# A change to a kernel

A Trainium2 kernel in raw Bass. Each change is traced through the code before it is run; then its result is given, and at the end why.

## The inputs

From the reference program:

~~~python
D_MODEL = 1024
BATCH = 1
SEQ = 256
DEPTH = 2
DEC_BATCH = 1
DEC_SEQ = 64
PAST_LEN = 256
CHUNK = 64
D_PLE = 256
N_ATT = (DEPTH + 1) // 2
N_REC = DEPTH // 2
HEAD_DIM = 64
FOX_HEADS = 8
Q_BLOCK = 128
SWA_HEADS = 8
SWA_KV_HEADS = 2
SWA_GROUP = SWA_HEADS // SWA_KV_HEADS
WINDOW = 128
WINDOW_CHUNKS = WINDOW // CHUNK
ML_HEADS = 4
ML_QK = 128
ML_V = 256
D_FF = 4096
CONV_W = 3
EPS = 1e-6
NEG = -1e30
ATT_SIZES = (FOX_HEADS * HEAD_DIM, FOX_HEADS * HEAD_DIM, FOX_HEADS * HEAD_DIM, FOX_HEADS, SWA_HEADS * HEAD_DIM, SWA_KV_HEADS * HEAD_DIM, SWA_KV_HEADS * HEAD_DIM)
REC_SIZES = (ML_HEADS * ML_QK, ML_HEADS * ML_QK, ML_HEADS * ML_V, ML_HEADS, ML_HEADS, ML_HEADS * ML_V)
ATT_IN = 3 * FOX_HEADS * HEAD_DIM + FOX_HEADS + SWA_HEADS * HEAD_DIM + 2 * SWA_KV_HEADS * HEAD_DIM
REC_IN = 2 * ML_HEADS * ML_QK + 2 * ML_HEADS * ML_V + 2 * ML_HEADS
ATT_OUT = (FOX_HEADS + SWA_HEADS) * HEAD_DIM
REC_OUT = ML_HEADS * ML_V
~~~

The reference program's inputs, by name, type and shape:

~~~text
x_prompt: float32 [1, 256, 1024]
x_sample: float32 [1, 64, 1024]
p_prompt: float32 [2, 1, 256, 256]
p_sample: float32 [2, 1, 64, 256]
cache_fox_k: float32 [1, 1, 256, 8, 64]
cache_fox_v: float32 [1, 1, 256, 8, 64]
cache_fox_logf: float32 [1, 1, 256, 8]
cache_swa_k: float32 [1, 1, 128, 2, 64]
cache_swa_v: float32 [1, 1, 128, 2, 64]
state_mlstm_c: float32 [1, 1, 4, 128, 256]
state_mlstm_n: float32 [1, 1, 4, 128]
state_mlstm_m: float32 [1, 1, 4]
state_ffn_conv: float32 [2, 1, 2, 4096]
ln_mix_pre: float32 [2, 1024]
ln_mix_post: float32 [2, 1024]
ln_ffn_pre: float32 [2, 1024]
ln_ffn_post: float32 [2, 1024]
w_att_in: float32 [1, 1024, 2312]
fox_fb: float32 [1, 8]
swa_sink: float32 [1, 8]
w_att_out: float32 [1, 1024, 1024]
w_rec_in: float32 [1, 1024, 3080]
rec_ig_b: float32 [1, 4]
rec_fg_b: float32 [1, 4]
rec_norm: float32 [1, 1024]
w_rec_out: float32 [1, 1024, 1024]
w_ffn_up: float32 [2, 1024, 8192]
ffn_conv_w: float32 [2, 3, 4096]
ffn_conv_b: float32 [2, 4096]
w_ffn_down: float32 [2, 4096, 1024]
w_ple: float32 [2, 256, 1024]
w_ple_gate: float32 [2, 1024, 1024]
~~~

## The kernel

This version passes the check below. Parts that the changes do not touch are left out, as marked.

~~~python
from contextlib import ExitStack
import concourse.bass as bass
from concourse import mybir
ACT = mybir.ActivationFunctionType
ALU = mybir.AluOpType
F32 = mybir.dt.float32
F32R = mybir.dt.float32r
X = mybir.AxisListType.X
P = 128
D = 1024
KT = D // P
TP, TS = 256, 64
T = TP + TS
# ... lines 14 to 18 left out
MH, DK, DV = 4, 128, 256
EPS = 1e-6
# ... lines 21 to 26 stand in the diff
REC_COLS = [{"q": 0, "k": 512, "v": 1024, "og": 2056}[kind] + P * j for kind, j in REC_UNITS]
REC_AT = {unit: i for i, unit in enumerate(REC_UNITS)}
UNITS, at = {}, 0
# ... lines 30 to 103 left out
    banks, turn, last, previous = [], [0, 0], {}, []
# ... lines 105 to 112 left out
        last[b] = n
# ... lines 114 to 122 left out
def encoder_step(nc, I, O):
    ctx = ExitStack()
    with ctx:
# ... lines 126 to 128 left out
        def sem(name):
            if name not in made:
                made[name] = ctx.enter_context(nc.semaphore(name))
            return made[name]
# ... lines 133 to 142 left out
        def scratch(name, shape, dt=F32):
            n = 4
            for s in shape[1:]:
                n *= s
            a = cursor[0]
            cursor[0] += (n + 31) // 32 * 32
            assert cursor[0] <= scr1, (name, cursor[0] - scr1)
            return nc_at(name, shape, dt, offset=a)
        xtok = scratch("xtok", [P, 3, D])
        petok = scratch("petok", [P, 2, 3, 256])
# ... lines 153 to 159 left out
        S_sb = scratch("S_sb", [P, 2, 1088])
        kcdup = scratch("kcdup", [P, 2, P])
        PTs = scratch("PTs", [P, 384])
# ... lines 163 to 172 left out
        Stok = scratch("Stok", [P, 3, 256])
# ... lines 174 to 176 left out
        Vtok = scratch("Vtok", [P, 3, 512])
        Ktok = scratch("Ktok", [P, 3, 512])
# ... lines 179 to 197 left out
        Vaug = scratch("Vaug", [P, MH, 3, DV + 1])
        Kg = scratch("Kg", [P, MH, 3, P])
        Dm = scratch("Dm", [P, MH, 448])
        Pm = scratch("Pm", [P, 2, 448])
        MT = scratch("MT", [P, 448])
# ... lines 203 to 211 stand in the diff
        yf = {n: scratch("y_" + n, [P, 2, 3]) for n in ("den", "r", "ss", "v", "w", "f")}
        Cp = nc_at("Cp", [P, MH, DV + 1], F32, offset=base + FT * T * 4 + 24 * T * 4)
        xT = sb("xT", [P, KT, T])
        hH = sb("hH", [P, KT, T], F32R)
        hL = sb("hL", [P, KT, T], F32R)
        mix = sb("mix", [P, KT, T])
        sqb = sb("sqb", [P, KT, T])
# ... lines 219 to 232 left out
        PC = sb("PC", [P, 2, P])
# ... lines 234 to 241 left out
        ident = sb("ident", [P, P])
# ... lines 243 to 256 left out
        def gid(name, i=0):
            return GROUPS[name, i]
        def gbank(g):
            return bank[BANKS[g]]
        def done(g):
            return bank_done[BANKS[g]]
        READ = {}
        def read_by(name, signal, n, earlier=0):
# ... lines 265 to 295 left out
        for gi in range(len(GROUPS)):
# ... lines 297 to 303 left out
        def bank_full(eng, g, it=0):
# ... lines 305 to 313 left out
                eng.wait_ge(sem("sq"), 8 * NORMS[stage] + j + 1)
                if n:
                    eng.wait_ge(sem("sq_added"), added(stage, n))
                ops.tensor_tensor(sqb[:, base, :], sqb[:, base, :], sqb[:, j, :], ALU.add).then_inc(sem("sq_added"), 1)
# ... lines 318 to 322 left out
        def _(sp):
# ... lines 324 to 333 left out
            for l in range(2):
# ... lines 335 to 340 left out
                with sp.Fori(0, FT // 2) as it:
                    for s in range(4):
# ... lines 343 to 346 left out
                        dst = raw[:, u % R, :].rearrange("p (k c) -> p k c", k=KT)
                        sp.dma_start(dst, src).then_inc(raw_landed[u % R], 16)
                u0 = UNITS[f"down{l}"]
                with sp.Fori(0, KT) as it:
                    for s in range(4):
                        u = u0 + s
                        sp.wait_ge(lo_ready, it * 4 + (u - R + 1))
                        src = I["w_ffn_down"][l][s * D:(s + 1) * D, bass.ds(it * P, P)].rearrange("(k p) c -> p k c", p=P)
                        dst = raw[:, u % R, :].rearrange("p (k c) -> p k c", k=KT)
# ... lines 356 to 360 left out
            for half in range(2):
                c = y_columns(half)
                for t in range(3):
                    sp.wait_ge(sem("ytok"), 3 * half + t + 1)
                    dst = O["y_prompt"][0, t * P:t * P + P] if t < 2 else O["y_sample"][0]
# ... lines 366 to 372 left out
        def _(pool):
            g = nc.gpsimd
            ch = sem("const_step")
# ... lines 376 to 414 left out
            pool.dma_start(sinkb[:], I["swa_sink"][0:1, :].to_broadcast([P, NH])).then_inc(ld_band, 16)
            for l in range(2):
                pool.dma_start(petok[:, l, 0:2, :], I["p_prompt"][l, 0].rearrange("(t p) d -> p t d", p=P)).then_inc(ld_pe, 16)
                pool.dma_start(petok[0:TS, l, 2, :], I["p_sample"][l, 0]).then_inc(ld_pe, 16)
            for i, nm in enumerate(("w_att_in", "w_rec_in")):
                c = (1536, 2048)[i]
                pool.dma_start(wnr[:, i], I[nm][0][:, c:c + 8].rearrange("(k p) c -> p k c", p=P)).then_inc(sem("ld_narrow"), 16)
# ... lines 422 to 427 stand in the diff
            pool.dma_start(bcol[0:4, 2:3], I["rec_fg_b"].rearrange("a h -> h a"), allow_slow_non_contiguous=True).then_inc(sem("ld_bias"), 16)
# ... lines 429 to 432 left out
            for i, nm in enumerate(("ln_mix_pre", "ln_mix_post", "ln_ffn_pre", "ln_ffn_post")):
# ... lines 434 to 439 left out
            def store(dst, src, short_rows=False):
                pool.dma_start(dst, src, allow_slow_non_contiguous=short_rows).then_inc(st, 16)
                n_st[0] += 1
            for l in range(2):
                if l == 0:
                    def spread_queries(s):
# ... lines 446 to 448 left out
                        g.tensor_copy(QB[64:128, s, 64:128], mix[64:128, tile, TP:T]).then_inc(sem("queries"), 1)
                    pool.wait_ge(sem("in_read0"), 1)
                    for group in range(2):
                        for half in range(2):
                            g.tensor_copy(kdup[64 * half:64 * half + 64, group, :], kplain[64 * group:64 * group + 64, :]).then_inc(sem("keys_doubled"), 1)
# ... lines 454 to 456 left out
                    store(O["s_swa_k"][0, 0, 0:64].rearrange("p h d -> p (h d)"), kcs[64:128, :])
                    store(O["s_swa_v"][0, 0, 0:64].rearrange("p h d -> p (h d)"), vcs[64:128, :])
                    pool.wait_ge(sem("lf_tok"), 1)
                    store(O["p_fox_logf"][0, 0].rearrange("(t p) h -> p t h", p=P), lftok[:, 0:2, :])
                    store(O["s_fox_logf"][0, 0], lftok[0:TS, 2, :])
                    for s in range(5, 8):
# ... lines 463 to 471 stand in the diff
                    g.memset(wide[:].bitcast(F32), 0.0)
                    g.memset(selM[:].bitcast(F32), 0.0).then_inc(sem("M_zero"), 1)
                    pool.dma_start(C[:, :, 0:DV], I["state_mlstm_c"][0, 0].rearrange("h k v -> k h v")).then_inc(sem("ld_state"), 16)
                    pool.dma_start(C[:, :, DV:DV + 1], I["state_mlstm_n"][0, 0].rearrange("h (k a) -> k h a", a=1),
                                   allow_slow_non_contiguous=True).then_inc(sem("ld_state"), 16)
                    pool.dma_start(m0[:], I["state_mlstm_m"][0].to_broadcast([P, MH])).then_inc(sem("ld_state"), 16)
# ... lines 478 to 490 stand in the diff
                        if e[0] == "W":
# ... lines 492 to 494 left out
                            g.tensor_tensor(mix[:, h, TP:T], mix[:, h, TP:T], sdec[:, h, :], ALU.mult).then_inc(sem("q_scaled"), 1)
                        elif e[0] == "Y":
                            h = e[1]
                            pool.wait_ge(sem("Yvar"), h + 1)
                            g.tensor_tensor(yf["w"][:, h % 2, :], yf["v"][:, h % 2, :], cst[:, 2:5], ALU.pow).then_inc(sem("Yroot"), 1)
                    pool.wait_ge(sem("C_new"), MH)
# ... lines 501 to 509 left out
                inverse_rms(f"ffnpre{l}")
# ... lines 511 to 519 stand in the diff
                    store(O["p_ml_n"][0, 0].rearrange("h (k a) -> k h a", a=1), Cp[:, :, DV:DV + 1], True)
                def ffn_round(it):
                    for s in range(2):
                        pool.wait_ge(sem(f"gelu{l}"), it * 2 + (s + 1))
                        pool.wait_ge(sem(f"us{l}"), it * 2 + (s + 1))
                        g.tensor_tensor(fb[:, s, 0:TP], cv[:, s, 0:TP], us[:, s, 0:TP], ALU.mult)
                        g.tensor_tensor(fb[:, s, TP:T], cv[:, s, TP + 2:T + 2], us[:, s, TP:T], ALU.mult)
                        tail = gp[:, s, 192:324].rearrange("p (b r) -> p b r", b=2)[:, :, 64:66]
                        dst = cs[:, :, bass.ds(it * 2 + s, 1)].rearrange("p (b r) j -> p b (r j)", b=2)
                        g.tensor_copy(dst, tail).then_inc(sem(f"f{l}"), 1)
# ... lines 530 to 541 left out
        def _(pe):
            mmul = nc.tensor.matmul
            trans = nc.tensor.transpose
# ... lines 545 to 562 left out
                        pe.wait_ge(sem("sq"), 8 * NORMS[summed] + k - 1)
# ... lines 564 to 582 left out
            def stats(stage):
                base = ADDED[stage][0] - 1
                pe.wait_ge(sem("sq_added"), added(stage, len(ADDED[stage])))
                tile_sums(base, base == 0)
                pe.wait_ge(sem("sq"), 8 * NORMS[stage] + KT)
                tile_sums(KT - 1, False, True)
            def spread_rms(stage):
                for t, (t0, n) in enumerate(TOK):
                    pe.wait_ge(sem("diag"), 3 * NORMS[stage] + t + 1)
                    m = mmul(bank[5][:, t0:t0 + n], ones[:], diag[:, t, P - n:P], start=True, stop=True)
                m.then_inc(sem("rms_rows"), 1)
# ... lines 594 to 604 stand in the diff
                gi = gid("par", i)
                bank_free(pe, gi)
                trans(gbank(gi)[:, 0:n], rows[0:n, l, :], ident[0:n, 0:n]).then_inc(done(gi), 1)
            for i in range(WARM):
                mmul(bank[7][:, 0:P], ones[:], ident[:], start=True, stop=True)
            pe.wait_ge(sem("ld_x"), 48)
# ... lines 611 to 617 stand in the diff
                if j >= 3:
                    for i in range(3):
                        mmul(bank[7][:, 0:P], ones[:], ident[:], start=True, stop=True)
            def narrow(l):
# ... lines 622 to 627 left out
                weights = wide if l else wide0
# ... lines 629 to 648 left out
            def input_attention():
# ... lines 650 to 653 left out
                for name, i in attention_events():
# ... lines 655 to 662 left out
                    elif name == "pe":
                        if i == 0:
# ... lines 665 to 671 stand in the diff
                        narrow(0)
# ... lines 673 to 688 left out
            def turn_cache(j):
# ... lines 690 to 697 left out
                m.then_inc(done(gi), 1)
            def turn_forget():
# ... lines 700 to 704 left out
                for t in range(2):
                    m = trans(gbank(gi)[0:8, 64 + t * P:64 + (t + 1) * P], clf[:, t, :], ident[:])
                m.then_inc(done(gi), 1)
            def turn_tok(name, i):
                gi = gid(name, i)
# ... lines 710 to 717 stand in the diff
                if s:
# ... lines 719 to 734 left out
                if fox:
                    for t in range(2):
                        for half in range(2):
                            hf, h = 64 * half, 2 * p + half
# ... lines 739 to 742 left out
                for t in range(2):
                    for half in range(2):
                        hf = 64 * half
# ... lines 746 to 751 left out
                mmul(bank[6][:, w:w + TS], QB[:, s, :], k[:, TP:T], start=False, stop=True, skip_group_check=True).then_inc(sem("s_done"), 1)
            def turn_weights(s):
                b = s % 2
                for half in range(2):
                    gi = gid(("pt_e", "pt_o")[half], s)
                    bank_free(pe, gi)
                    pe.wait_ge(sem("p_ready"), 5 * s + 2 * half + 2)
                    for i, c in enumerate((0, P, 2 * P)):
                        m = trans(gbank(gi)[:, i * P:(i + 1) * P], S_sb[:, b, 384 * half + c:384 * half + c + P], ident[:])
                    m.then_inc(done(gi), 1)
                gi = gid("pt_s", s)
                bank_free(pe, gi)
                pe.wait_ge(sem("p_ready"), 5 * s + 5)
# ... lines 765 to 771 stand in the diff
                bank_free(pe, gi)
# ... lines 773 to 775 left out
                c = [(2 * p + half) * 64 if fox else P + (p // 2) * 64 for half in range(2)]
                V = Vtok if fox else Stok
                for t in range(2):
                    for half in range(2):
                        hf, W = 64 * half, (PTe, PTo)[half]
# ... lines 781 to 796 stand in the diff
                bank_free(pe, gi)
                pe.wait_ge(sem("Kg"), MH)
                pe.wait_ge(sem("vtok_read"), 8)
                for t in range(2):
                    m = mmul(gbank(gi)[:, 0:DV + 1], Kg[:, h, t, :], Vaug[:, h, t, :], start=t == 0, stop=t == 1)
                m.then_inc(done(gi), 1)
            def input_recurrent():
                for e in recurrent_events():
# ... lines 805 to 816 left out
                    elif name == "rows":
# ... lines 818 to 825 stand in the diff
                        gi = gid("spread", h)
# ... lines 827 to 833 stand in the diff
                        bank_free(pe, gi)
                        pe.wait_ge(sem("in_read1"), REC_AT["k", h] + 1)
# ... lines 836 to 849 stand in the diff
                        pe.wait_ge(sem("in_read1"), REC_AT["v", 2 * h + 1] + 1)
                        for i, tiles in enumerate(((0, 1), (2,))):
# ... lines 852 to 860 stand in the diff
                        b = h % 2
                        pe.wait_ge(sem("vtok_read"), 2 * h + 2)
                        pe.wait_ge(sem("M_init"), 1)
# ... lines 864 to 870 stand in the diff
                            if t == 2:
# ... lines 872 to 892 stand in the diff
                else:
# ... lines 894 to 901 left out
                if l == 1:
                    prompt_state(0)
                    pe.wait_ge(sem("C_new"), MH)
# ... lines 905 to 984 left out
        def _(act):
            A = nc.scalar.activation
# ... lines 987 to 989 left out
            def hi(u, it=None):
# ... lines 991 to 999 left out
                A(wh[:, u % R, :], raw[:, u % R, :], ACT.Copy).then_inc(hi_ready, 1)
            def prenorm(l, j, col):
                A(hH[:, j, :], xT[:, j, :], ACT.Copy, scale=NC[:, l, col + j:col + j + 1]).then_inc(sem("h_hi"), 1)
                A(sqb[:, j, :], xT[:, j, :], ACT.Square).then_inc(sem("sq"), 1)
            def tok_copy(name, i):
                gi = gid(name, i)
                b = gbank(gi)
# ... lines 1007 to 1014 stand in the diff
                    act.wait_ge(sem("s_moved"), 5 * s + i + 1)
                    A(S_sb[:, b, c:c + w], S_sb[:, b, c:c + w], ACT.Exp, scale=-1.0, bias=nmax[:, b, i:i + 1],
                      accum_out=aden[:, b, i:i + 1]).then_inc(sem("s_exp"), 1)
                if s < 4:
                    act.wait_ge(sem("sink_in"), s + 1)
                    A(es[:, b, :], dm[:, b, :], ACT.Exp).then_inc(sem("sink_exp"), 1)
            def pt_copy(s):
                gi = gid("pt_e", s)
                bank_full(act, gi)
                if s:
                    act.wait_ge(done(gid("o", s - 1)), s)
                A(PTe[:], gbank(gi)[:, 0:384], ACT.Copy).then_inc(sem("pt_e"), 1)
                gi = gid("pt_s", s)
# ... lines 1028 to 1034 stand in the diff
                A(OH[:, K_ORDER[s], :], gbank(gi)[:, 0:T], ACT.Copy).then_inc(sem("o_hi0"), 1)
            def input_attention():
                for j in range(KT):
                    act.wait_ge(sem("x_in"), j + 1)
                    if j == 0:
                        act.wait_ge(sem("par_in"), 1)
                    A(hH[:, j, :], xT[:, j, :], ACT.Copy, scale=NC[:, 0, 64 + j:65 + j]).then_inc(sem("h_hi"), 1)
# ... lines 1042 to 1044 left out
                for j in range(KT):
                    A(sqb[:, j, :], xT[:, j, :], ACT.Square).then_inc(sem("sq"), 1)
# ... lines 1047 to 1052 left out
                for r0 in range(0, P, 32):
                    ins = A(selR[r0:r0 + 8, :], ident[0:8, 0:8], ACT.Copy)
# ... lines 1055 to 1086 left out
            def input_recurrent():
                u0 = UNITS["in1"]
                act.wait_ge(sem("M_zero"), 1)
                for i, (part, c) in enumerate(((wnH, 0), (wnH, 4), (wnL, 0), (wnL, 4))):
                    ins = A(wide[:, :, 32 * i:32 * i + 4], part[:, :, c:c + 4].bitcast(F32), ACT.Copy)
# ... lines 1092 to 1094 left out
                for e in recurrent_events():
                    name, a = e[0], e[1:]
                    if name == "unit":
                        i = a[0]
                        hi(u0 + i + R)
                        if i == 3:
                            act.wait_ge(sem("lf_abs"), 2)
                            A(zl, zl, ACT.Exp, scale=-1.0).then_inc(sem("lf_exp"), 1)
                            act.wait_ge(sem("lf_exp"), 2)
                            A(zl, zl, ACT.Ln, bias=cst[0:4, 1:2]).then_inc(sem("lf_ln"), 1)
                        elif i == 4:
                            act.wait_ge(sem("mu_ready"), 1)
                            A(NM[0:4, :], mu, ACT.Copy, scale=-1.0).then_inc(sem("mu_hi"), 1)
# ... lines 1108 to 1110 left out
                            A(sig[:, j, :], sig[:, j, :], ACT.Sigmoid).then_inc(sem("og"), 1)
# ... lines 1112 to 1118 stand in the diff
                        for part, dst in ((32, zf), (96, zl), (64, zi)):
                            ins = A(dst, gbank(gi)[part:part + 4, 0:T], ACT.Copy)
                        ins.then_inc(sem("z_parts"), 1)
                    elif name == "spread":
# ... lines 1123 to 1125 left out
                        act.wait_ge(sem("rows_read"), 1)
# ... lines 1127 to 1134 stand in the diff
                        gi = gid("ktok", h)
# ... lines 1136 to 1143 stand in the diff
                        gi = gid("vtok", 2 * h)
                        bank_full(act, gi)
# ... lines 1146 to 1161 stand in the diff
                            act.wait_ge(sem("mo_f"), j + 1)
                            A(OH[:, j, :], obuf[:, v, :], ACT.Copy).then_inc(sem("o_hi1"), 1)
            hi(0)
            for l in range(2):
# ... lines 1166 to 1169 left out
                for i in range(8):
                    gi = gid(f"out{l}", i)
                    bank_full(act, gi)
                    A(sqb[:, i, :], gbank(gi)[:, 0:T], ACT.Square).then_inc(sem("sq"), 1)
                    A(mix[:, i, :], gbank(gi)[:, 0:T], ACT.Copy, scale=NC[:, l, 72 + i:73 + i]).then_inc(sem("mixed"), 1)
# ... lines 1175 to 1193 left out
                def ffn_round(it, first=False):
# ... lines 1195 to 1198 left out
                    for s in range(2):
# ... lines 1200 to 1203 left out
                        A(cv[:, s, :], gp[:, s, 2:T + 4], ACT.Identity, scale=PC[:, l, bass.ds(j + 64, 1)],
                          bias=PC[:, l, bass.ds(j + 96, 1)]).then_inc(sem(f"cv{l}"), 1)
# ... lines 1206 to 1220 left out
                            A(sqb[:, i, :], gbank(gi)[:, 0:T], ACT.Square).then_inc(sem("sq"), 1)
# ... lines 1222 to 1263 left out
        def _(dve):
# ... lines 1265 to 1305 left out
            def scaled(l, i, dst, rows=slice(0, P), factor=None, src_rows=None, last=True, name=None):
                sr = src_rows or rows
                src = gbank(gid(name or f"in{l}", i))[sr, 0:T]
                if factor is None:
                    ins = V.tensor_tensor(dst, src, rstd[sr, :], ALU.mult)
                else:
                    ins = V.scalar_tensor_tensor(out=dst, in0=src, scalar=factor, in1=rstd[sr, :], op0=ALU.mult, op1=ALU.mult)
# ... lines 1313 to 1341 left out
            def scores_moved(s):
# ... lines 1343 to 1349 left out
                for i, (bk, c0, c, w) in enumerate(pieces(s)):
                    if i % 2 == 0:
                        dve.wait_ge(sem("s_done"), 3 * s + i // 2 + 1)
                    V.tensor_tensor_reduce(out=S_sb[:, b, c:c + w], in0=bank[bk][:, c0:c0 + w], in1=masks[i], scale=-1.0,
                                           scalar=3e38 if fox else nsink5[:, s, i:i + 1], op0=ALU.add, op1=ALU.min,
                                           accum_out=nmax[:, b, i:i + 1]).then_inc(sem("s_moved"), 1)
# ... lines 1356 to 1358 left out
            def normalise(s):
# ... lines 1360 to 1367 left out
                for i, (_, _, c, w) in enumerate(pieces(s)):
                    V.tensor_scalar(S_sb[:, b, c:c + w], S_sb[:, b, c:c + w], ainv[:, b, i:i + 1], None, ALU.mult).then_inc(sem("p_ready"), 1)
            def pt_copy(s):
                gi = gid("pt_o", s)
                bank_full(dve, gi)
                if s:
                    dve.wait_ge(done(gid("o", s - 1)), s)
                V.tensor_copy(PTo[:], gbank(gi)[:, 0:384]).then_inc(sem("pt_o"), 1)
            def o_lo(s):
# ... lines 1377 to 1382 stand in the diff
                    n = (P, 96 + 8 * (i // 2))[i % 2]
                    V.tensor_copy((PC, NC)[i % 2][:, i // 2, 0:n], gbank(gid("par", i))[:, 0:n]).then_inc(sem("par_in"), 1)
                def x_in(j):
                    gi = gid("x", j)
                    bank_full(dve, gi)
                    V.tensor_copy(xT[:, j, :], gbank(gi)[:, 0:T]).then_inc(sem("x_in"), 1)
# ... lines 1389 to 1455 left out
            def cache_in(j):
# ... lines 1457 to 1465 left out
                for half in range(2):
                    src = sinkb[:].rearrange("p (a b) -> p a b", b=2)[:, :, half:half + 1]
                    rows = slice(64 * half, 64 * half + 64)
                    V.tensor_copy(sink5[:, :, 2 * half:2 * half + 1], src)
                    V.tensor_copy(sink5[:, :, 2 * half + 1:2 * half + 2], src)
                    ins = V.tensor_copy(sink5[rows, :, 4:5], src[rows])
# ... lines 1472 to 1503 left out
            def running_rows():
# ... lines 1505 to 1514 left out
                dve.wait_ge(sem("M_init"), 1)
                V.scalar_tensor_tensor(out=G[0:4, :], in0=zi, scalar=bcol[0:4, 1:2], in1=Brow, op0=ALU.add, op1=ALU.subtract).then_inc(step, 1)
                dve.wait_ge(step, 4)
                for c, n, first in ((0, TP, 0.0), (TP, TS, bcol[0:4, 3:4])):
                    ins = V.tensor_tensor_scan(out=mu[:, c:c + n], data0=one.to_broadcast([4, n]), data1=G[0:4, c:c + n], initial=first,
# ... lines 1520 to 1523 left out
            def input_recurrent():
                st = sem("y_step")
                ns = [0]
                def link(ins):
                    ns[0] += 1
                    ins.then_inc(st, 1)
                    dve.wait_ge(st, ns[0])
                u0 = UNITS["in1"]
                def in1_read(i):
                    bank_full(dve, gid("in1", i))
                    kind, j = REC_UNITS[i]
                    if kind == "k":
                        scaled(1, i, mix[:, 4 + j, :], factor=DK ** -0.5)
                    else:
                        scaled(1, i, {"q": mix, "v": sqb, "og": sig}[kind][:, j, :])
                def head_norm(h):
                    b = h % 2
# ... lines 1541 to 1554 stand in the diff
                    link(V.tensor_tensor(v, v, r, ALU.mult))
                    V.tensor_scalar(v, v, EPS, None, ALU.add).then_inc(sem("Yvar"), 1)
                def head_scale(h):
                    b = h % 2
                    r, f = yf["r"][:, b, :], yf["f"][:, b, :]
# ... lines 1560 to 1567 stand in the diff
                        i = a[0]
                        if i == 2:
# ... lines 1570 to 1579 left out
                        if i == 4:
                            dve.wait_ge(sem("mu_hi"), 1)
                            V.scalar_tensor_tensor(out=NM[32:36, :], in0=mu, scalar=-1.0, in1=NM[0:4, :].bitcast(F32),
                                                   op0=ALU.mult, op1=ALU.subtract).then_inc(sem("mu_split"), 1)
# ... lines 1584 to 1586 left out
                    elif name == "narrow":
                        gate_rows()
# ... lines 1589 to 1597 stand in the diff
                        bank_full(dve, gi)
                        V.tensor_tensor(Dm[:, h, 0:TP], gbank(gi)[:, 0:TP], MT[:, 0:TP], ALU.add)
                        V.tensor_tensor(Dm[:, h, TP:448], gbank(gi)[:, P:T], MT[:, TP:448], ALU.add).then_inc(sem("D_raw"), 1)
                    elif name == "W":
# ... lines 1602 to 1604 left out
                        if h >= 2:
# ... lines 1606 to 1612 stand in the diff
                        head_scale(a[0])
                    elif name == "Cs":
# ... lines 1615 to 1617 left out
                        V.scalar_tensor_tensor(out=C[:, h, :], in0=C[:, h, :], scalar=sdec[:, h, TS - 1:TS], in1=gbank(gi)[:, 0:DV + 1],
                                               op0=ALU.mult, op1=ALU.add).then_inc(sem("C_new"), 1)
# ... lines 1620 to 1718 left out
    arrays, ins = {}, {}
# ... lines 1720 to 1722 left out
        ins[name] = nc.dram_tensor(f"in_{name}", a.shape, F32, kind="ExternalInput").ap()
# ... lines 1724 to 1727 left out
~~~

## The check

Each version is built for the chip and then run in the instruction-level simulator with its race detector on. The run must end, and the outputs must be finite and agree with the reference within bounds. A version can fail by a data race, a semaphore race, a deadlock, NaN or inf, wrong values, a read of memory that it has not written, or a refusal by the build. The simulator fills memory that was never written with NaN and refuses most reads of bytes that still belong to an earlier tile. The race detector takes semaphore waits and drains, with what follows from them, as order. Queue order serves between TensorE's matmuls and transposes, except in the row-tile case below; on another engine it does not order a compute instruction's write after an earlier compute instruction's read, whatever the distance. It also counts as data races, when nothing orders them, two engines on one PSUM bank and 32-partition quadrant, reads included; two matmuls from different row tiles of one tiling mode into one bank and quadrant; and two Pool instructions in which different Q7 cores both read or both write the same 16 partitions, the cores being counted from each operand's start partition. A wait on an engine's compute instruction covers its earlier compute instructions. Most reads of SBUF or PSUM bytes last written under another tensor's name are refused, padding included.

## Change 1, to the kernel above

~~~diff
--- before.py
+++ after.py
@@ -21,6 +21,7 @@
 NEG = -1e30
 R = 4
 TOK = [(0, 128), (128, 128), (256, 64)]
+TURNED = [(slice(0, P), slice(0, P)), (slice(P, TP), slice(0, P)), (slice(T - P, T), slice(TS, P))]
 ATT_COLS = [2056, 2184] + [1544 + P * p for p in range(4)] + [512 * j + P * p for p in range(4) for j in range(3)]
 REC_UNITS = ([("q", h) for h in range(4)] + [("k", h) for h in range(4)] + [("v", j) for j in range(4)] + [("og", 0), ("og", 1), ("v", 4), ("v", 5)]
              + [("og", 2), ("og", 3), ("v", 6), ("v", 7)] + [("og", j) for j in range(4, 8)])
@@ -203,9 +204,9 @@
         C = scratch("C", [P, MH, DV + 1])
         Y = scratch("Y", [P, 2, 3, DV])
         wide = scratch("wide", [P, KT, 100], F32R)
-        NM = scratch("NM", [36, T], F32R)
-        selM = scratch("selM", [36, MH], F32R)
-        G = scratch("G", [36, T])
+        NM = scratch("NM", [P, T], F32R)
+        selM = scratch("selM", [P, MH], F32R)
+        G = scratch("G", [P, T])
         tokG = scratch("tokG", [P, 3, 36])
         sdec = scratch("sdec", [P, MH, TS])
         m0 = scratch("m0", [P, MH])
@@ -422,6 +423,8 @@
             pool.dma_start(prow[0:96, 0, :], I["ffn_conv_w"][0].rearrange("t (j c) -> (t j) c", c=P)).then_inc(par0, 16)
             pool.dma_start(prow[96:128, 0, :], I["ffn_conv_b"][0].rearrange("(j c) -> j c", c=P)).then_inc(par0, 16)
             inverse_rms("mixpre0")
+            pool.wait_ge(sem("x_in"), KT)
+            g.memset(PTs[0:TS, P:3 * P], 0.0).then_inc(sem("PT_zero"), 1)
             pool.dma_start(kcache[:], I["cache_fox_k"][0, 0].rearrange("(t p) h d -> p t (h d)", p=P)).then_inc(ld_cache, 16)
             pool.dma_start(bcol[:, 0:1], I["fox_fb"].rearrange("a h -> h a"), allow_slow_non_contiguous=True).then_inc(sem("ld_bias"), 16)
             pool.dma_start(bcol[0:4, 1:2], I["rec_ig_b"].rearrange("a h -> h a"), allow_slow_non_contiguous=True).then_inc(sem("ld_bias"), 16)
@@ -463,9 +466,9 @@
                         spread_queries(s)
                     pool.wait_ge(sem("vt_read"), 5)
                     store(O["p_fox_v"][0, 0].rearrange("(t p) h d -> p t (h d)", p=P), Vtok[:, 0:2, :])
-                    store(O["s_fox_v"][0, 0].rearrange("p h d -> p (h d)"), Vtok[0:TS, 2, :])
+                    store(O["s_fox_v"][0, 0].rearrange("p h d -> p (h d)"), Vtok[TS:P, 2, :])
                     store(O["p_swa_v"][0, 0].rearrange("p h d -> p (h d)"), Stok[:, 1, P:2 * P])
-                    store(O["s_swa_v"][0, 0, 64:128].rearrange("p h d -> p (h d)"), Stok[0:TS, 2, P:2 * P])
+                    store(O["s_swa_v"][0, 0, 64:128].rearrange("p h d -> p (h d)"), Stok[TS:P, 2, P:2 * P])
                 else:
                     signal, value = FULL[gid("down0", 7)]
                     pool.wait_ge(signal, value)
@@ -478,13 +481,19 @@
                     g.memset(NM[:].bitcast(F32), 0.0)
                     g.memset(G[:], 0.0)
                     g.memset(Vaug[:, :, :, DV:DV + 1], 1.0)
+                    g.memset(Vaug[0:TS, :, 2, 0:DV], 0.0)
+                    g.memset(Pm[0:TS, :, 384:448], 0.0)
+                    g.memset(Kg[0:TS, :, 2, :], 0.0)
+                    g.memset(Y[0:TS, :, 2, :], 0.0)
+                    g.memset(tokG[0:TS, 2, :], 0.0)
                     g.memset(yf["ss"][:], 1.0)
                     g.memset(yf["den"][:], 1.0)
                     link(g.memset(MT[:], 0.0))
                     for c in (0, 256):
                         link(g.affine_select(out=MT[:, c:c + P], in_=MT[:, c:c + P], compare_op=ALU.is_ge, fill=NEG, base=0,
                                              pattern=[[1, P]], channel_multiplier=-1))
-                    g.tensor_copy(MT[0:64, 384:448], MT[0:64, 0:64]).then_inc(sem("M_init"), 1)
+                    g.tensor_copy(MT[TS:P, 384:448], MT[TS:P, TS:P]).then_inc(sem("M_init"), 1)
+                    pool.wait_ge(sem("M_init"), 1)
                     add_squares(pool, g, "mixpre1")
                     inverse_rms("mixpre1")
                     for e in recurrent_events():
@@ -511,9 +520,9 @@
                 if l == 0:
                     pool.wait_ge(sem("kt_read"), 5)
                     store(O["p_fox_k"][0, 0].rearrange("(t p) h d -> p t (h d)", p=P), Ktok[:, 0:2, :])
-                    store(O["s_fox_k"][0, 0].rearrange("p h d -> p (h d)"), Ktok[0:TS, 2, :])
+                    store(O["s_fox_k"][0, 0].rearrange("p h d -> p (h d)"), Ktok[TS:P, 2, :])
                     store(O["p_swa_k"][0, 0].rearrange("p h d -> p (h d)"), Stok[:, 1, 0:P])
-                    store(O["s_swa_k"][0, 0, 64:128].rearrange("p h d -> p (h d)"), Stok[0:TS, 2, 0:P])
+                    store(O["s_swa_k"][0, 0, 64:128].rearrange("p h d -> p (h d)"), Stok[TS:P, 2, 0:P])
                 else:
                     pool.wait_ge(sem("Cp"), MH)
                     store(O["p_ml_c"][0, 0].rearrange("h k v -> k h v"), Cp[:, :, 0:DV])
@@ -594,11 +603,12 @@
             def rms_at(stage, at):
                 return lambda k: spread_rms(stage) if k == at else None
             def turn_rows(gi, n_rows, src, col):
-                for t, (t0, n) in enumerate(TOK):
-                    m = trans(gbank(gi)[:, t0:t0 + n], src(t, n)[:, col * P:(col + 1) * P], ident[0:n, 0:n])
+                for t in range(3):
+                    m = trans(gbank(gi)[:, t * P:(t + 1) * P], src(t)[:, col * P:(col + 1) * P], ident[:])
                 m.then_inc(done(gi), 1)
             pe.wait_ge(sem("const"), 1)
             pe.wait_ge(sem("const_step"), 3)
+            pe.wait_ge(sem("pads"), 2)
             def parameters(i):
                 l, rows = i // 2, (prow, nrow)[i % 2]
                 n = (P, 96 + 8 * l)[i % 2]
@@ -611,7 +621,7 @@
             for j in range(KT):
                 gi = gid("x", j)
                 bank_free(pe, gi)
-                turn_rows(gi, T, lambda t, n: xtok[0:n, t, :], j)
+                turn_rows(gi, T, lambda t: xtok[:, t, :], j)
                 if j == 1:
                     pe.wait_ge(sem("ld_norms0"), 16 * 5)
                     parameters(1)
@@ -665,7 +675,7 @@
                             pe.wait_ge(sem("ld_pe"), 64)
                         gi = gid("pe", i)
                         bank_free(pe, gi)
-                        turn_rows(gi, T, lambda t, n: petok[0:n, i // 2, t, :], i % 2)
+                        turn_rows(gi, T, lambda t: petok[:, i // 2, t, :], i % 2)
                     elif name == "cache":
                         turn_cache(i)
                     elif name == "narrow":
@@ -710,8 +720,8 @@
                 bank_free(pe, gi)
                 src = (sqb[:, 4, :] if i == 0 else sqb[:, i - 1, :]) if name == "vt" else (kplain[:] if i == 0 else kT[:, i - 1, :])
                 pe.wait_ge(sem("in_read0"), (2 if i == 0 else 9 + 3 * (i - 1)) if name == "vt" else (1 if i == 0 else 8 + 3 * (i - 1)))
-                for t, (t0, n) in enumerate(TOK):
-                    m = trans(gbank(gi)[0:n, t * P:(t + 1) * P], src[:, t0:t0 + n], ident[:])
+                for t, (tokens, _) in enumerate(TURNED):
+                    m = trans(gbank(gi)[:, t * P:(t + 1) * P], src[:, tokens], ident[:])
                 m.then_inc(done(gi), 1)
             def scores(s):
                 fox, p = s > 3, s % 4
@@ -765,7 +775,7 @@
                 n = 2 if s > 3 else 1
                 for i in range(n):
                     trans(gbank(gi)[:, i * P:(i + 1) * P], S_sb[:, b, 768 + i * P:768 + (i + 1) * P], ident[:])
-                trans(gbank(gi)[0:64, n * P:(n + 1) * P], S_sb[:, b, 768 + n * P:768 + n * P + 64], ident[:]).then_inc(done(gi), 1)
+                trans(gbank(gi)[:, n * P:(n + 1) * P], S_sb[:, b, 768 + n * P - 64:768 + n * P + 64], ident[:]).then_inc(done(gi), 1)
             def values(s):
                 fox, p = s > 3, s % 4
                 gi = gid("o", s)
@@ -781,16 +791,17 @@
                         mmul(gbank(gi)[hf:hf + 64, t * P:TP], V[:, t, c[half]:c[half] + 64], W[:, 2 * t * P:2 * t * P + (2 - t) * P],
                              start=t == 0, stop=t == 1)
                 pe.wait_ge(sem("pt_s"), s + 1)
+                if s == 0:
+                    pe.wait_ge(sem("PT_zero"), 1)
                 n = 2 if fox else 1
                 for i in range(n + 1):
                     for half in range(2):
                         hf = 64 * half
                         if i == n:
-                            v, w = V[0:64, 2, c[half]:c[half] + 64], PTs[0:64, n * P + hf:n * P + hf + 64]
+                            v = V[:, 2, c[half]:c[half] + 64]
                         else:
                             v = vcache[:, i, c[half]:c[half] + 64] if fox else vcs[:, c[half] - P:c[half] - P + 64]
-                            w = PTs[:, i * P + hf:i * P + hf + 64]
-                        m = mmul(gbank(gi)[hf:hf + 64, TP:T], v, w, start=i == 0, stop=i == n)
+                        m = mmul(gbank(gi)[hf:hf + 64, TP:T], v, PTs[:, i * P + hf:i * P + hf + 64], start=i == 0, stop=i == n)
                 m.then_inc(done(gi), 1)
             def prompt_state(h):
                 gi = gid("Cp", h)
@@ -818,8 +829,8 @@
                         gi = gid("rows")
                         bank_free(pe, gi)
                         pe.wait_ge(sem("rows_ready"), 1)
-                        for t, (t0, n) in enumerate(TOK):
-                            m = trans(gbank(gi)[0:n, t * 36:(t + 1) * 36], G[:, t0:t0 + n], ident[0:36, 0:36])
+                        for t, (tokens, _) in enumerate(TURNED):
+                            m = trans(gbank(gi)[:, t * P:(t + 1) * P], G[:, tokens], ident[:])
                         m.then_inc(done(gi), 1)
                     elif name == "spread":
                         h = a[0]
@@ -827,7 +838,7 @@
                         bank_free(pe, gi)
                         pe.wait_ge(sem("mu_split"), 1)
                         pe.wait_ge(sem("sel_M"), 1)
-                        mmul(gbank(gi)[:, 0:T], selM[:, h:h + 1].to_broadcast([36, P]), NM[:], start=True, stop=True).then_inc(done(gi), 1)
+                        mmul(gbank(gi)[:, 0:T], selM[:, h:h + 1].to_broadcast([P, P]), NM[:], start=True, stop=True).then_inc(done(gi), 1)
                     elif name == "W":
                         h = a[0]
                         gi = gid("W", h)
@@ -836,14 +847,14 @@
                         b, q, k = gbank(gi), mix[:, h, :], mix[:, 4 + h, :]
                         mmul(b[:, 0:TP], k[:, 0:P], q[:, 0:TP], start=True, stop=True)
                         mmul(b[:, TP:TP + P], k[:, P:TP], q[:, P:TP], start=True, stop=True)
-                        mmul(b[0:TS, 384:448], k[:, TP:T], q[:, TP:T], start=True, stop=True).then_inc(done(gi), 1)
+                        mmul(b[:, 384:448], k[:, T - P:T], q[:, TP:T], start=True, stop=True).then_inc(done(gi), 1)
                     elif name == "ktok":
                         h = a[0]
                         gi = gid("ktok", h)
                         bank_free(pe, gi)
                         pe.wait_ge(sem("in_read1"), REC_AT["k", h] + 1)
-                        for t, (t0, n) in enumerate(TOK):
-                            m = trans(gbank(gi)[0:n, t * P:(t + 1) * P], mix[:, 4 + h, t0:t0 + n], ident[:])
+                        for t, (tokens, _) in enumerate(TURNED):
+                            m = trans(gbank(gi)[:, t * P:(t + 1) * P], mix[:, 4 + h, tokens], ident[:])
                         m.then_inc(done(gi), 1)
                     elif name == "vtok":
                         h = a[0]
@@ -852,9 +863,8 @@
                             gi = gid("vtok", 2 * h + i)
                             bank_free(pe, gi)
                             for c, t in enumerate(tiles):
-                                t0, n = TOK[t]
                                 for v in range(2):
-                                    m = trans(gbank(gi)[0:n, c * DV + v * P:c * DV + (v + 1) * P], sqb[:, 2 * h + v, t0:t0 + n], ident[:])
+                                    m = trans(gbank(gi)[:, c * DV + v * P:c * DV + (v + 1) * P], sqb[:, 2 * h + v, TURNED[t][0]], ident[:])
                             m.then_inc(done(gi), 1)
                     elif name == "Y":
                         h = a[0]
@@ -864,7 +874,7 @@
                         pe.wait_ge(sem("P"), h + 1)
                         terms = [[(Pm[:, b, 0:P], Vaug[:, h, 0, :])],
                                  [(Pm[:, b, P:TP], Vaug[:, h, 0, :]), (Pm[:, b, TP:TP + P], Vaug[:, h, 1, :])],
-                                 [(Pm[0:TS, b, 384:448], Vaug[0:TS, h, 2, :]), (mix[:, h, TP:T], C[:, h, :])]]
+                                 [(Pm[:, b, 448 - P:448], Vaug[:, h, 2, :]), (mix[:, h, T - P:T], C[:, h, :])]]
                         for t in range(3):
                             gi = gid("Y", 3 * h + t)
                             bank_free(pe, gi)
@@ -872,21 +882,23 @@
                                 pe.wait_ge(sem("q_scaled"), h + 1)
                                 pe.wait_ge(sem("ld_state"), 48)
                             for i, (weights, values) in enumerate(terms[t]):
-                                m = mmul(gbank(gi)[0:TOK[t][1], 0:DV + 1], weights, values, start=i == 0, stop=i == len(terms[t]) - 1)
+                                m = mmul(gbank(gi)[:, 0:DV + 1], weights, values, start=i == 0, stop=i == len(terms[t]) - 1)
                             m.then_inc(done(gi), 1)
                     elif name == "Cs":
                         h = a[0]
                         gi = gid("Cs", h)
                         bank_free(pe, gi)
                         pe.wait_ge(sem("Kg"), h + 1)
-                        mmul(gbank(gi)[:, 0:DV + 1], Kg[0:TS, h, 2, :], Vaug[0:TS, h, 2, :], start=True, stop=True).then_inc(done(gi), 1)
+                        mmul(gbank(gi)[:, 0:DV + 1], Kg[:, h, 2, :], Vaug[:, h, 2, :], start=True, stop=True).then_inc(done(gi), 1)
                     elif name == "heads":
                         h = a[0]
                         pe.wait_ge(sem("Yn"), 3 * h + 3)
                         for v in range(2):
                             gi = gid("heads", 2 * h + v)
                             bank_free(pe, gi)
-                            turn_rows(gi, T, lambda t, n: Y[0:n, h % 2, t, :], v)
+                            for t in (0, 2, 1):
+                                m = trans(gbank(gi)[:, TURNED[t][0]], Y[:, h % 2, t, v * P:(v + 1) * P], ident[:])
+                            m.then_inc(done(gi), 1)
             for l in range(2):
                 if l == 0:
                     input_attention()
@@ -1007,8 +1019,7 @@
                 bank_full(act, gi)
                 dst, c = (Stok, P if name == "vt" else 0) if i == 0 else ((Vtok if name == "vt" else Ktok), (i - 1) * P)
                 t = 1 if (name, i) == ("kt", 0) else 0
-                A(dst[:, t:2, c:c + P], b[:, t * P:TP].rearrange("p (t c) -> p t c", c=P), ACT.Copy)
-                A(dst[0:TS, 2, c:c + P], b[0:TS, TP:TP + P], ACT.Copy).then_inc(sem(f"{name}_read"), 1)
+                A(dst[:, t:3, c:c + P], b[:, t * P:3 * P].rearrange("p (t c) -> p t c", c=P), ACT.Copy).then_inc(sem(f"{name}_read"), 1)
             def weights(s):
                 b = s % 2
                 for i, (_, _, c, w) in enumerate(pieces(s)):
@@ -1028,7 +1039,7 @@
                 bank_full(act, gi)
                 n = 2 if s > 3 else 1
                 A(PTs[:, 0:n * P], gbank(gi)[:, 0:n * P], ACT.Copy)
-                A(PTs[0:64, n * P:(n + 1) * P], gbank(gi)[0:64, n * P:(n + 1) * P], ACT.Copy).then_inc(sem("pt_s"), 1)
+                A(PTs[TS:P, n * P:(n + 1) * P], gbank(gi)[TS:P, n * P:(n + 1) * P], ACT.Copy).then_inc(sem("pt_s"), 1)
             def o_hi(s):
                 gi = gid("o", s)
                 bank_full(act, gi)
@@ -1112,7 +1123,7 @@
                     elif name == "rows":
                         act.wait_ge(sem("rows_read"), 1)
                         A(tokG[:, 0:2, 32:36], tokG[:, 0:2, 32:36], ACT.Exp, scale=-1.0)
-                        A(tokG[0:TS, 2, 32:36], tokG[0:TS, 2, 32:36], ACT.Exp, scale=-1.0).then_inc(sem("m_scales"), 1)
+                        A(tokG[TS:P, 2, 32:36], tokG[TS:P, 2, 32:36], ACT.Exp, scale=-1.0).then_inc(sem("m_scales"), 1)
                     elif name == "narrow":
                         gi = gid("narrow1", 0)
                         bank_full(act, gi)
@@ -1127,8 +1138,8 @@
                         act.wait_ge(sem("ld_state"), 48)
                         A(sdec[:, h, :], gbank(gi)[:, TP:T], ACT.Exp, bias=m0[:, h:h + 1]).then_inc(sem("sdec"), 1)
                         for t, (c, w) in enumerate(((0, TP), (TP, P), (384, TS))):
-                            n = TOK[t][1]
-                            ins = A(Dm[0:n, h, c:c + w], Dm[0:n, h, c:c + w], ACT.Exp, bias=tokG[0:n, t, h:h + 1])
+                            rows = TURNED[t][1]
+                            ins = A(Dm[rows, h, c:c + w], Dm[rows, h, c:c + w], ACT.Exp, bias=tokG[rows, t, h:h + 1])
                         ins.then_inc(sem("D"), 1)
                     elif name == "ktok":
                         h = a[0]
@@ -1136,8 +1147,8 @@
                         bank_full(act, gi)
                         act.wait_ge(sem("D"), h + 1)
                         for t, last in enumerate((TP - 1, 383, 447)):
-                            n = TOK[t][1]
-                            ins = A(Kg[0:n, h, t, :], gbank(gi)[0:n, t * P:(t + 1) * P], ACT.Copy, scale=Dm[0:n, h, last:last + 1])
+                            rows = TURNED[t][1]
+                            ins = A(Kg[rows, h, t, :], gbank(gi)[rows, t * P:(t + 1) * P], ACT.Copy, scale=Dm[rows, h, last:last + 1])
                         ins.then_inc(sem("Kg"), 1)
                     elif name == "vtok":
                         h = a[0]
@@ -1146,16 +1157,16 @@
                         A(Vaug[:, h, 0:2, 0:DV], gbank(gi)[:, :].rearrange("p (t c) -> p t c", t=2), ACT.Copy).then_inc(sem("vtok_read"), 1)
                         gi = gid("vtok", 2 * h + 1)
                         bank_full(act, gi)
-                        A(Vaug[0:TS, h, 2, 0:DV], gbank(gi)[0:TS, 0:DV], ACT.Copy).then_inc(sem("vtok_read"), 1)
+                        A(Vaug[TS:P, h, 2, 0:DV], gbank(gi)[TS:P, 0:DV], ACT.Copy).then_inc(sem("vtok_read"), 1)
                     elif name == "Y":
                         h = a[0]
                         if h >= 2:
                             bank_full(act, gid("heads", 2 * (h - 2) + 1))
                         for t in range(3):
-                            n = TOK[t][1]
+                            rows = TURNED[t][1]
                             gi = gid("Y", 3 * h + t)
                             bank_full(act, gi)
-                            A(Y[0:n, h % 2, t, :], gbank(gi)[0:n, 0:DV], ACT.Square, accum_out=yf["ss"][0:n, h % 2, t:t + 1]).then_inc(sem("Yss"), 1)
+                            A(Y[rows, h % 2, t, :], gbank(gi)[rows, 0:DV], ACT.Square, accum_out=yf["ss"][rows, h % 2, t:t + 1]).then_inc(sem("Yss"), 1)
                     elif name == "heads":
                         for v in range(2):
                             j = 2 * a[0] + v
@@ -1377,6 +1388,8 @@
                 dve.wait_ge(sem("o_hi0"), s + 1)
                 j = K_ORDER[s]
                 V.tensor_tensor(OL[:, j, :], gbank(gid("o", s))[:, 0:T], OH[:, j, :].bitcast(F32), ALU.subtract).then_inc(sem("o_lo0"), 1)
+            V.memset(xtok[TS:P, 2, :], 0.0).then_inc(sem("pads"), 1)
+            V.memset(petok[TS:P, :, 2, :], 0.0).then_inc(sem("pads"), 1)
             def input_attention():
                 def par_in(i):
                     bank_full(dve, gid("par", i))
@@ -1541,14 +1554,14 @@
                     den, r, v, ss = (yf[nm][:, b, :] for nm in ("den", "r", "v", "ss"))
                     dve.wait_ge(sem("m_scales"), 1)
                     for t in range(3):
-                        n = TOK[t][1]
+                        rows = TURNED[t][1]
                         gi = gid("Y", 3 * h + t)
                         dve.wait_ge(sem("Yss"), 3 * h + t + 1)
-                        ins = V.tensor_scalar(den[0:n, t:t + 1], gbank(gi)[0:n, DV:DV + 1], -1.0, tokG[0:n, t, 32 + h:33 + h], ALU.mult, ALU.max)
+                        ins = V.tensor_scalar(den[rows, t:t + 1], gbank(gi)[rows, DV:DV + 1], -1.0, tokG[rows, t, 32 + h:33 + h], ALU.mult, ALU.max)
                     link(ins)
                     for t in range(3):
-                        n = TOK[t][1]
-                        ins = V.tensor_tensor(den[0:n, t:t + 1], gbank(gid("Y", 3 * h + t))[0:n, DV:DV + 1], den[0:n, t:t + 1], ALU.max)
+                        rows = TURNED[t][1]
+                        ins = V.tensor_tensor(den[rows, t:t + 1], gbank(gid("Y", 3 * h + t))[rows, DV:DV + 1], den[rows, t:t + 1], ALU.max)
                     link(ins)
                     link(V.reciprocal(r, den))
                     link(V.scalar_tensor_tensor(out=v, in0=ss, scalar=1.0 / DV, in1=r, op0=ALU.mult, op1=ALU.mult))
@@ -1560,8 +1573,8 @@
                     dve.wait_ge(sem("Yroot"), h + 1)
                     link(V.tensor_tensor(f, yf["w"][:, b, :], r, ALU.mult))
                     for t in range(3):
-                        n = TOK[t][1]
-                        V.tensor_scalar(Y[0:n, b, t, :], gbank(gid("Y", 3 * h + t))[0:n, 0:DV], f[0:n, t:t + 1], None, ALU.mult).then_inc(sem("Yn"), 1)
+                        rows = TURNED[t][1]
+                        V.tensor_scalar(Y[rows, b, t, :], gbank(gid("Y", 3 * h + t))[rows, 0:DV], f[rows, t:t + 1], None, ALU.mult).then_inc(sem("Yn"), 1)
                 for e in recurrent_events():
                     name, a = e[0], e[1:]
                     if name == "unit":
@@ -1589,9 +1602,9 @@
                     elif name == "rows":
                         gi = gid("rows")
                         bank_full(dve, gi)
-                        src = gbank(gi)[:, 0:108].rearrange("p (t c) -> p t c", t=3)
+                        src = gbank(gi)[:, 0:3 * P].rearrange("p (t c) -> p t c", t=3)[:, :, 0:36]
                         V.tensor_copy(tokG[:, 0:2, :], src[:, 0:2, :])
-                        V.tensor_copy(tokG[0:TS, 2, :], src[0:TS, 2, :]).then_inc(sem("rows_read"), 1)
+                        V.tensor_copy(tokG[TS:P, 2, :], src[TS:P, 2, :]).then_inc(sem("rows_read"), 1)
                     elif name == "spread":
                         h = a[0]
                         gi = gid("spread", h)
@@ -1606,7 +1619,7 @@
                             bank_full(dve, gid("Y", 3 * (h - 2) + 2))
                         bank_full(dve, gi)
                         V.tensor_tensor(Pm[:, h % 2, 0:384], gbank(gi)[:, 0:384], Dm[:, h, 0:384], ALU.mult)
-                        V.tensor_tensor(Pm[0:TS, h % 2, 384:448], gbank(gi)[0:TS, 384:448], Dm[0:TS, h, 384:448], ALU.mult).then_inc(sem("P"), 1)
+                        V.tensor_tensor(Pm[TS:P, h % 2, 384:448], gbank(gi)[TS:P, 384:448], Dm[TS:P, h, 384:448], ALU.mult).then_inc(sem("P"), 1)
                     elif name == "Y":
                         head_norm(a[0])
                     elif name == "scale":
~~~

### Trace

1. The hunks, in order.
- `TURNED`: token slices (0:128, 128:256, 192:320), row slices (0:128, 0:128, 64:128).
- `NM`, `selM`, `G` grow from 36 to 128 partitions.
- Pool: wait `x_in` ≥ 8, memset `PTs[0:64, 128:384]`, new semaphore `PT_zero`.
- Pool stores of the V and K sample rows read partitions 64:128.
- Pool, l=1: five new memsets on rows 0:64 (`Vaug`, `Pm`, `Kg`, `Y`, `tokG`); the `MT` copy moves to rows 64:128; self-wait on `M_init`.
- PE: `turn_rows` writes three full 128-column blocks; wait `pads` ≥ 2; callers pass whole `xtok`/`petok`.
- PE: `turn_tok`, last transpose of `turn_weights`, `values`, rows, spread, W, ktok, vtok, Y, Cs, heads widened to 128 rows.
- ACT: `tok_copy` merged; `pt_copy`, rows, `Dm`, `Kg`, `Vaug`, `Y` use rows 64:128.
- DVE: two pad memsets with `pads`; `head_norm`, `head_scale`, rows, W use rows 64:128.

2. Space. `scratch` counts `shape[1:]` only, so `NM`, `selM` and `G` cost the same bytes. The widest new PSUM outputs are 384 columns (rows, x, pe), under 512.

3. Pads. Does anything else touch `xtok[64:128, 2]` or `petok[64:128, :, 2]`? The printed `petok` load writes `petok[0:TS, l, 2, :]`, which is disjoint. The `xtok` load is left out. PE waits `pads` ≥ 2 before the first transpose; one engine increments it in queue order. The transpose of tile 2 puts the sample tokens in columns 256:320 and zeros in 320:384, and `x_in` reads `0:T`.

4. `PT_zero` and deadlock. Pool waits for `x_in` = 8 after `inverse_rms("mixpre0")`, whose body is left out. That stage's squares come from ACT after `act.wait_ge(sem("x_in"), j + 1)` for j up to 7, so `x_in` = 8 needs nothing Pool issues later.

5. Attention values. For s ≤ 3, n = 1: the last transpose reads `S_sb` columns 832:960 and writes bank columns 128:256, so output row r is column 832 + r. Rows 64:128 are columns 896:960, the sample keys, and ACT copies exactly those. For s > 3 the columns are 960:1088, inside 1088. `V[:, 2]` rows 0:64 hold tokens 192:256, written by the merged `tok_copy`, and are finite. They meet `PTs` rows 0:64. For s = 0..3 columns 128:256 of those rows are zero. For s = 4..7 ACT overwrites 0:256 on all rows, the last block is 256:384, and its rows 0:64 stay zero. The order 0..7 never needs 128:256 zero again after s = 4.

6. Is the Pool memset of `PTs` ordered with ACT's writes? At s = 0 ACT writes `[:, 0:128]` and `[64:128, 128:256]`, both disjoint from it. At s = 4 ACT writes `[:, 0:256]`, which overlaps. ACT waits `done(gid("o", s - 1))` in `pt_copy`, and `values(0)` waited for `PT_zero`, so the overlap is ordered through PE.

7. Pool cores, counted from each operand's start partition. The old copy wrote `MT[0:64, 384:448]` from `MT[0:64, 0:64]`, so partition p went to core p // 16, as in every `MT[:]` instruction. The new copy starts at 64, so cores 0..3 handle partitions 64..127, where the memset and both `affine_select` used cores 4..7. Does that race backwards? `link(g.memset(MT[:], 0.0))` and the two linked selects wait on completion, and that wait covers the earlier memsets. Forwards, the new `pool.wait_ge(sem("M_init"), 1)` puts everything later after the copy. The Trainium skill, GPSIMD Engine Reference, warns that consecutive Pool instructions are no barrier between cores; these waits supply one. The new memsets all start at partition 0, as `NM[:]`, `G[:]` and `wide[:]` do, so each 16-partition group keeps its core. The `PTs` memset also starts at 0; its neighbours are `inverse_rms` and DMAs.

8. Mask values. `MT[64:128, 64:128]` after the select keeps column c where c − p ≥ 0. With c = 64 + j and p = 64 + i this is j ≥ i, causal for sample key i and query j. DVE's `Dm[:, h, TP:448]` adds `MT[:, TP:448]` on all rows, and rows 0:64 of 384:448 are zero from the memset.

9. Who orders the five new memsets before their users? All precede the `M_init` increment.
- `tokG[0:64, 2]`: DVE waits `M_init` in `running_rows`. No printed access reads these rows.
- `Pm`, `Vaug`: PE waits `M_init` in Y. DVE's `Pm[:, h % 2, 0:384]` is disjoint from 384:448.
- `Kg[0:64, :, 2]`: Cs waits `Kg`. That follows `D`, which follows `rows_read`, which follows DVE's `M_init` wait.
- `Y[0:64, :, 2]`: heads waits `Yn`, from the same DVE.
Are the older bytes free? The branch opens with a wait on `FULL[gid("down0", 7)]`, and the `Vaug` column memset sits beside the new ones. The aliasing lines (179 to 197) are left out.

10. Y, tile 2. `Pm[:, b, 320:448]` as weights gives output row r from column 320 + r. Rows 64:128 use columns 384:448, where `Pm` rows 0:64 are zero and rows 64:128 hold the sample weights. `Vaug[:, h, 2]` rows 0:64 are 0 in 0:DV and 1.0 in column DV, times zero. Columns 320:384 were written by the DVE instruction before the one that increments `P`. Output rows 0:64 are finite and unread.

11. `mix[:, h, 192:320]` now reaches columns 192:256. Pool's `q_scaled` writes only 256:320, and PE waits `q_scaled` ≥ h + 1 at t == 2. The W matmul gives row r from key 192 + r, so rows 64:128 match `TURNED[2][1]`. Cs contracts over zero `Kg` rows and finite `Vaug` rows.

12. Spread. `selM[:]` and `NM[:]` are zeroed over all 128 partitions, and the broadcast is 128 × 128. `G[:]` is zeroed likewise; after the transposes the 36 useful columns of each block sit at t·128, which the new `src` selects.

13. Heads. The order is t = 0, 2, 1: tile 2 writes columns 192:320, zeros in 192:256; tile 1 then writes 128:256 over them. The Trainium skill, PSUM — Partial Sum Buffer, says matmuls start and complete in program order, and that one with `first_mm` overwrites while one without adds where bits are set. The page does not say which flag the builder's fp32 transpose carries. If it added, tile 2 would add the zero from `Y[0:64, :, 2]` onto what a reused bank holds there where bits are set, as any first write would. The overwriting reading gives the right value.

14. Counts. `tok_copy` still increments `vt_read`/`kt_read` once per call, so the waits for 5 hold. For ("kt", 0), t = 1 reads columns 128:384 as two blocks into `dst[:, 1:3]`. `yf` rows 0:64 of tile 2 keep the 1.0 memsets, so the reciprocal stays finite.

15. Weighing. No printed line shows a certain fault. The riskiest new access is the `MT` copy starting at partition 64, with its shifted cores; the linked selects close it before and `pool.wait_ge(sem("M_init"), 1)` closes it after. Remaining doubt lies with unprinted aliasing under the early `PTs` and pad memsets. The forecast is a pass.

Verdict before the run: it passes the check (chance of passing: 66 in 100).

### Result

The version passed the check. It also gave the right result on a Trainium2 chip.

## Why change 1 passed

A near version failed with a data race:

~~~text
RaceCondition: Serialization hazard (Pool instruction with Q7 core 0 reading SBUF partitions 64-79 then Pool instruction with Q7 core 4 reading SBUF partitions 64-79): the earlier instruction is Pool instruction #225 and engine Pool is only synchronized with Pool instructions through #224 when the current instruction issues; two Q7 cores both reading, or both writing, the same 16 SBUF partitions at the same time can corrupt data and hang the Pool engine (seen on trn2 hardware). Make the Pool engine wait for the earlier instruction's completion before it issues the current one.
Earlier instruction:
[cut]
~~~

From that version to this one:

~~~diff
--- before.py
+++ after.py
@@ -494,4 +494,5 @@
                                              pattern=[[1, P]], channel_multiplier=-1))
                     g.tensor_copy(MT[TS:P, 384:448], MT[TS:P, TS:P]).then_inc(sem("M_init"), 1)
+                    pool.wait_ge(sem("M_init"), 1)
                     add_squares(pool, g, "mixpre1")
                     inverse_rms("mixpre1")
~~~

The fragile place is the Pool copy that now starts at partition 64: `g.tensor_copy(MT[TS:P, 384:448], MT[TS:P, TS:P])`. The check counts Q7 cores from each operand's start partition, so core 0 serves partitions 64-79 here. A Pool instruction whose operand starts at partition 0 serves them with core 4 (64 // 16).

The message states the rule: two cores both reading, or both writing, the same 16 partitions at once is a hazard, whatever the tensor. It names core 0, then core 4, reading partitions 64-79, with Pool synchronized only through #224. Instruction #225 is likely this copy: the selects before it are linked, and the only differing line follows it. The later reader is likely the first add on `sqb[:, base, :]` in `add_squares(pool, g, "mixpre1")`; the message does not name it.

`pool.wait_ge(sem("M_init"), 1)` waits for the copy's completion and closes this. The old copy needed no wait, since it started at partition 0 and kept the usual cores.

The Trainium skill, GPSIMD Engine Reference, agrees that consecutive Pool instructions are no barrier between cores. On trn2 this has been seen to corrupt data and hang the engine, as the message says; the near version was not run on a chip.

The trace in hindsight. Step 7 decided it: it counted cores from start partition 64, closed the earlier side with the linked selects and the later side with `pool.wait_ge(sem("M_init"), 1)`. It did not name the add that follows.

Step 9 holds on `tokG[0:64, 2]`: no printed access reads these rows. Its `Kg` chain "`D`, which follows `rows_read`" holds through ACT's printed wait on `rows_read`.

Steps 3, 4 and 9 rested on left-out lines (the `xtok` load, `inverse_rms`, scratch aliasing); step 13 left the transpose flag open. The pass settles the aliasing and deadlock doubts for this run, and the chip result agrees with the heads order.

To carry over. When a change moves a Pool instruction's operand to a start partition other than 0, recount which Q7 core serves each 16 partitions, and check for a completion wait both before and after it, even where the neighbouring Pool instructions only read other tensors.
